# A change to a kernel

A Trainium2 kernel in Tile. Each change is traced through the code before it is run; then its result is given, and at the end why.

## The inputs

From the reference program:

~~~python
D_MODEL = 1024
BATCH = 1
SEQ = 512
DEPTH = 1
ATTN_HEADS = 8
ATTN_KV_HEADS = 2
ATTN_HEAD_DIM = 128
IDX_HEADS = 4
IDX_HEAD_DIM = 64
TOPK_MAX = 256
Q_BLOCK = 128
ROPE_THETA = 500000.0
ROPE_FRACTION = 4
SSD_EXPAND = 2
SSD_D_INNER = SSD_EXPAND * D_MODEL
SSD_HEAD_DIM = 64
SSD_HEADS = SSD_D_INNER // SSD_HEAD_DIM
SSD_GROUPS = 4
SSD_STATE = 128
SSD_CONV = 4
SSD_CHUNK = 128
SSD_CONV_CH = SSD_D_INNER + 2 * SSD_GROUPS * SSD_STATE
MEM_LEN = 256
MEM_HEADS = 4
MEM_HEAD_DIM = D_MODEL // MEM_HEADS
PEER_HEADS = 8
PEER_N_KEYS = 128
PEER_N_EXPERTS = PEER_N_KEYS * PEER_N_KEYS
PEER_KEY_DIM = 128
PEER_TOPK = 16
PEER_TOKEN_BLOCK = 128
N_BRANCHES = 2
EPS = 1e-6
IN_SPLIT_SIZES = (
    ATTN_HEADS * ATTN_HEAD_DIM,
    ATTN_KV_HEADS * ATTN_HEAD_DIM,
    ATTN_KV_HEADS * ATTN_HEAD_DIM,
    IDX_HEADS * IDX_HEAD_DIM,
    IDX_HEAD_DIM,
    IDX_HEADS,
    SSD_D_INNER,
    SSD_CONV_CH,
    SSD_HEADS,
    N_BRANCHES * D_MODEL,
)
~~~

The reference program's inputs, by name, type and shape:

~~~text
x: float32 [1, 512, 1024]
mem: float32 [1, 256, 1024]
positions: int32 [1, 512]
norm_mix_g: float32 [1, 1024]
w_in: float32 [1, 1024, 9060]
conv_w: float32 [1, 4, 1, 3072]
conv_b: float32 [1, 3072]
dt_bias: float32 [1, 32]
a_log: float32 [1, 32]
d_skip: float32 [1, 32]
ssd_norm_g: float32 [1, 2048]
w_attn_branch: float32 [1, 1024, 1024]
w_ssd_branch: float32 [1, 2048, 1024]
w_out: float32 [1, 1024, 1024]
norm_cross_g: float32 [1, 1024]
norm_mem_g: float32 [1, 1024]
w_cross_q: float32 [1, 1024, 1024]
w_cross_kv: float32 [1, 1024, 2048]
w_cross_out: float32 [1, 1024, 1024]
norm_ffn_g: float32 [1, 1024]
w_peer_q: float32 [1, 1024, 2048]
peer_sub_keys: float32 [1, 8, 2, 128, 128]
peer_u: float32 [1, 16384, 1024]
peer_v: float32 [1, 16384, 1024]
norm_final_g: float32 [1024]
~~~

## The kernel

This version passes the check below. Parts that the changes do not touch are left out, as marked.

~~~python
import math
from contextlib import ExitStack
import numpy as np
import concourse.bass as bass
import concourse.tile as tile
from concourse import mybir
from concourse._compat import with_exitstack
F32 = mybir.dt.float32
R = mybir.dt.float32r
F16 = mybir.dt.float16
BF = mybir.dt.bfloat16
I32 = mybir.dt.int32
U32 = mybir.dt.uint32
AF = mybir.ActivationFunctionType
OP = mybir.AluOpType
AX = mybir.AxisListType
PSUM = bass.MemoryType.PSUM
DRAM = bass.MemoryType.DRAM
T = 512
D = 1024
KC = 8
NEG = -1.0e38
TAKEN = -3.0e38
LIMIT = -2.0e38
EPS = 1e-6
PC = {}
# ... lines 27 to 31 left out
NPRM = _at
CC = {}
# ... lines 34 to 38 left out
NCST = _at
CH_IQ, CH_MISC, CH_K, CH_V, CH_XBC, CH_Q, CH_Z, CH_G = 0, 2, 3, 5, 7, 31, 39, 55
N_CH = 71
N_KEPT = 64
DENSE = 384
NTB = DENSE // 128
TG = 16
A8 = 8
P1G, P2G = 2, 0
NEARLY = 2
DELAY = 3
@with_exitstack
def tile_hybrid(ctx, tc, xT, memT, pos, prm, cst, win, wab, wsb, wou, wcq, wckv, wco, wpq, subk, uT, utab, vtab,
                gffn, gfin, out):
    nc = tc.nc
    V, S, G, TE, SY = nc.vector, nc.scalar, nc.gpsimd, nc.tensor, nc.sync
    const = ctx.enter_context(tc.tile_pool(name="const", bufs=1))
    dram = ctx.enter_context(tc.tile_pool(name="dram", bufs=1, space=DRAM))
    cs = const.tile([128, NCST], F32, name="cs")
    pr = const.tile([128, NPRM], F32, name="pr")
    ones = const.tile([128, 128], F32, name="ones")
    onet = const.tile([128, 1], F32, name="onet")
    zero4 = const.tile([128, 4], F32, name="zero4")
    def cc(n, w=None):
        return cs[:, CC[n]:CC[n] + (w or 128)]
    def pc(n, j=0):
        return pr[:, PC[n] + j:PC[n] + j + 1]
# ... lines 66 to 68 left out
    def split(hi, lo, src, lo_eng=None):
        S.copy(hi, src)
        return (lo_eng or V).tensor_tensor(lo, src, hi.bitcast(F32), op=OP.subtract)
    def rsqrt_small(pool, ss, n, scale):
        v = pool.tile([128, 4], F32, name="rq_v", tag="rq_v", bufs=2)[:, :n]
        yi = pool.tile([128, 4], I32, name="rq_i", tag="rq_i", bufs=2)[:, :n]
        q = pool.tile([128, 4], F32, name="rq_q", tag="rq_q", bufs=2)[:, :n]
        V.tensor_scalar(v, ss, scale, EPS, op0=OP.mult, op1=OP.add)
        V.tensor_scalar(yi, v.bitcast(I32), -0.5, 1597463007.0, op0=OP.mult, op1=OP.add)
        y = yi.bitcast(F32)
        for _ in range(3):
            V.tensor_tensor(q, y, y, op=OP.mult)
            V.scalar_tensor_tensor(q, q, -0.5, v, op0=OP.mult, op1=OP.mult)
            V.scalar_tensor_tensor(y, q, 1.5, y, op0=OP.add, op1=OP.mult)
        return y
# ... lines 84 to 88 left out
    wp = pre.enter_context(tc.tile_pool(name="wp", bufs=2))
    sl = pre.enter_context(tc.tile_pool(name="sl", bufs=6))
    pp = pre.enter_context(tc.tile_pool(name="pp", bufs=3, space=PSUM))
    def slot(name, dt=F32):
        return sl.tile([128, KC, T], dt, name=name, tag="slot")
    def psum(tag="mm", name=None):
        return pp.tile([128, 512], F32, name=name or tag, tag=tag, bufs={"mm": 3, "sm": 3, "ac": 2}[tag])
    def wtile(src, eng=None):
        raw = wp.tile([128, KC, 128], F32, name="wr", tag="wr", bufs=3)
        SY.dma_start(raw, src)
        hi = wp.tile([128, KC, 128], R, name="wh", tag="wh")
        lo = wp.tile([128, KC, 128], R, name="wl", tag="wl")
        split(hi, lo, raw, eng or G)
        return hi, lo
    def mm3(ps, w, xh, xl, n=T, m=128, first=True, last=True, late_xl=False):
        hi, lo = w
        a, b, c = (hi, xh), (hi, xl), (lo, xh)
        order = [(*p, k) for k in range(KC) for p in (a, b)] + [(*c, k) for k in range(KC)]
        if late_xl:
            order = [(*p, k) for p in (a, c, b) for k in range(KC)]
        for i, (w_, x_, k) in enumerate(order):
            TE.matmul(ps[:m, :n], w_[:, k, :m], x_[:, k, :n], start=first and i == 0,
                      stop=last and i == len(order) - 1)
    def square(src, n, eng=None):
        sq = gen("sq")[:, :n]
        if eng is None:
            S.activation(sq, src, AF.Square)
        else:
            eng.tensor_tensor(sq, src, src, op=OP.mult)
        return sq
    def sum_small(ps, sq, n, first=True, last=True):
        nb = n // 128
        if first:
            TE.matmul(ps[:, :nb], ones, zero4[:, :nb], start=True, stop=False)
        for b in range(nb):
            TE.matmul(ps[:, b:b + 1], sq[:, b * 128:(b + 1) * 128], ones[:, 0:1], start=False,
                      stop=last and b == nb - 1)
    def add_square(acc, src, n, first):
        if first:
            S.activation(acc, src, AF.Square)
        else:
            V.tensor_tensor(acc, acc, square(src, n), op=OP.add)
    def rsqrt_bc(ss, n, width):
        return bcast(rsqrt_small(const, ss[:, :n // 128], n // 128, 1.0 / width), n)
    def bcast(y, n):
        pb = psum("sm", "ps_rs")
        for b in range(n // 128):
            TE.matmul(pb[:, b * 128:(b + 1) * 128], y[:, b:b + 1].to_broadcast([128, 128]), ident,
                      start=True, stop=True)
        return pb[:, :n]
    def norm_chunk(k, src, gname, H, L, n, rs):
        t = gen("nt")[:, :n]
        V.scalar_tensor_tensor(t, src, pc(gname, k), rs, op0=OP.mult, op1=OP.mult)
        split(H[:, k, :n], L[:, k, :n], t)
    atx = ExitStack()
    at = atx.enter_context(tc.tile_pool(name="at", bufs=1))
    wkA = ExitStack()
    wk = wkA.enter_context(tc.tile_pool(name="wk", bufs=2))
    GEN = {"gen": 11}
    def gen(name, dt=F32, p=128):
        tag = name if name in GEN else "gen"
        return wk.tile([p, T], dt, name=name, tag=tag, bufs=GEN[tag])
    x_sb = slot("x_sb")
    gH, gL = slot("gH", R), slot("gL", R)
    SY.dma_start(pr, prm)
    early = []
    for k in range(KC):
        SY.dma_start(x_sb[:, k, :], xT[:, k, :])
        x_k = x_sb[:, k, :]
        if k == 1:
            early.append(wtile(win[0], V))
        S.activation(gH[:, k, :], x_k, AF.Copy, scale=pc("g_mix", k))
        V.scalar_tensor_tensor(gL[:, k, :], x_k, pc("g_mix", k), gH[:, k, :].bitcast(F32),
                               op0=OP.mult, op1=OP.subtract)
        if k == 0:
            ssx = gen("ssx")
            S.activation(ssx, x_k, AF.Square)
        else:
            G.tensor_tensor(ssx, ssx, square(x_k, T), op=OP.add)
        if k == 5:
            SY.dma_start(cs, cst)
            posi = gen("posi", I32)
            SY.dma_start(posi, bass.AP(tensor=pos.tensor, offset=pos.offset, ap=[[0, 128], [1, T]]))
    ss = psum("ac", "ss")
    early += [wtile(win[1]), wtile(win[2])]
    posf = gen("posf")
    V.tensor_copy(posf, posi)
    trig = {}
    def tables(j, nm):
        ang = gen("ang")
        kk = gen("angk")
        V.tensor_scalar(ang, posf, cs[:, CC["inv"] + j:CC["inv"] + j + 1], None, op0=OP.mult)
        V.tensor_scalar(kk, ang, 1.0 / (2 * math.pi), None, op0=OP.mult)
        V.tensor_scalar(kk, kk, 12582912.0, None, op0=OP.add)
# ... lines 183 to 186 left out
        for c in (c1, c2, c3):
            V.scalar_tensor_tensor(ang, kk, -c, ang, op0=OP.mult, op1=OP.add)
        V.tensor_scalar(ang, ang, -3.1415925, 3.1415925, op0=OP.max, op1=OP.min)
        sn = wk.tile([128, T], F32, name=f"sin_{nm}", bufs=1)
        co = wk.tile([128, T], F32, name=f"cos_{nm}", bufs=1)
        S.activation(sn, ang, AF.Sin)
        S.activation(co, ang, AF.Sin, scale=0.5)
        V.tensor_tensor(co, co, co, op=OP.mult)
        V.tensor_scalar(co, co, -2.0, 1.0, op0=OP.mult, op1=OP.add)
        trig[nm] = (co, sn)
    iq = [wk.tile([128, T], F32, name=f"iq{c}", bufs=1) for c in range(2)]
    kT = [wk.tile([128, T], F32, name=f"kT{c}", bufs=1) for c in range(2)]
    raw = []
    for c in range(4):
        if c == 3:
            early.append(wtile(win[CH_K]))
        raw.append(psum("mm", "ps_in"))
        mm3(raw[c], early[c], gH, gL)
        if c == 0:
# ... lines 206 to 214 left out
    for k in range(KC):
# ... lines 216 to 219 left out
        if k == 4:
            V.tensor_tensor(kT[0], raw[3], rs, op=OP.mult)
    tables(1, "i")
    tables(0, "q")
    def proj(ch, m=128):
        ps = psum("mm", "ps_in")
        mm3(ps, wtile(win[ch]), aH, aL, m=m)
        return ps
    def rope(ps, dst, kind, p=128):
        co, sn = trig[kind]
        if ps is not None:
            S.copy(dst[:p], ps[:p])
        t = gen("rp_t")
        blocks = [(0, 64)] if kind == "q" else [(o, o + 64) for o in range(0, p, 64)]
        for o, _ in blocks:
            V.tensor_tensor(t[o:o + 32], dst[o + 32:o + 64], sn[o + 32:o + 64], op=OP.mult)
            V.tensor_tensor(t[o + 32:o + 64], dst[o:o + 32], sn[o:o + 32], op=OP.mult)
        e = blocks[-1][1]
        V.tensor_tensor(dst[:e], dst[:e], co[:e], op=OP.mult)
        V.tensor_tensor(dst[:e], dst[:e], t[:e], op=OP.add)
    ik = wk.tile([128, T], F32, name="ik", bufs=1)
# ... lines 241 to 249 left out
    iw = wk.tile([128, 4, 4], F32, name="iw", bufs=1)
    vt = wk.tile([128, 4, 256], F32, name="vt", bufs=1)
    masks = [None] + [wk.tile([128, (b + 1) * 128], BF, name=f"mask{b}", bufs=1) for b in range(1, 4)]
    def choose():
# ... lines 254 to 257 left out
        for b in range(1, 4):
            n = (b + 1) * 128
            sc = wk.tile([128, T], F32, name="sc", tag="sc", bufs=2)
            for h in range(4):
                p0 = 64 * (h % 2)
                ps = psum("sm", "ps_ix")
                TE.matmul(ps[:, :n], iq[h // 2][p0:p0 + 64, b * 128:(b + 1) * 128], ik[p0:p0 + 64, :n],
                          start=True, stop=True)
                rl = gen("rl")
                S.activation(rl[:, :n], ps[:, :n], AF.Relu)
                if h == 0:
                    V.tensor_scalar(sc[:, :n], rl[:, :n], iw[:, b, h:h + 1], None, op0=OP.mult)
                else:
                    V.scalar_tensor_tensor(sc[:, :n], rl[:, :n], iw[:, b, h:h + 1], sc[:, :n],
                                           op0=OP.mult, op1=OP.add)
                yield
            V.tensor_tensor(sc[:, n - 128:n], sc[:, n - 128:n], cneg, op=OP.add)
            m8 = wk.tile([128, 16, 8], F32, name="m8", tag="m8", bufs=2)
            for r in range(16):
                V.max(out=m8[:, r, :], in_=sc[:, :n])
                V.match_replace(out=sc[:, :n], in_to_replace=m8[:, r, :], in_values=sc[:, :n], imm_value=TAKEN)
                yield
            V.tensor_scalar(masks[b], sc[:, :n], LIMIT, NEG, op0=OP.is_gt, op1=OP.mult)
    def steps():
        ST = at.tile([64, T], F32, name="ST")
        ab = gen("ab", p=32)
        S.activation(ab, dx, AF.Abs)
        S.activation(ab, ab, AF.Exp, scale=-1.0)
        S.activation(ab, ab, AF.Ln, bias=onet[:32])
        V.scalar_tensor_tensor(ST[0:32], dx, 0.0, ab, op0=OP.max, op1=OP.add)
        na = at.tile([32, 1], F32, name="na")
        S.activation(na, pr[:32, PC["a_log"]:PC["a_log"] + 1], AF.Exp)
        V.tensor_scalar(na, na, -1.0, None, op0=OP.mult)
        V.tensor_scalar(ST[32:64], ST[0:32], na, None, op0=OP.mult)
        yield
        ps_dt = psum("sm", "ps_dt")
        for c in range(4):
            TE.transpose(ps_dt[:, c * 64:(c + 1) * 64], ST[:, c * 128:(c + 1) * 128], ident[:64, :64])
        dtm = at.tile([128, 4, 64], F32, name="dtm")
        V.tensor_copy(dtm.rearrange("p a b -> p (a b)"), ps_dt[:, :256])
        adt = at.tile([128, 128], F32, name="adt")
        V.tensor_copy(adt.rearrange("p (a b) -> p a b", a=4), dtm[:, :, 32:64])
        yield
        ps_a = psum("sm", "ps_a")
        TE.matmul(ps_a[:, :128], tri, adt, start=True, stop=True)
        acs = at.tile([128, 4, 32], F32, name="acs")
        V.tensor_copy(acs.rearrange("p a b -> p (a b)"), ps_a[:, :128])
        one1 = at.tile([128, 128], F32, name="one1")
        V.memset(one1, 1.0)
        ps_t = psum("sm", "ps_t")
        TE.matmul(ps_t[:, :128], one1, adt, start=True, stop=True)
        dte = at.tile([128, 4, 32], F32, name="dte")
        cdec = at.tile([128, 4, 32], F32, name="cdec")
        V.tensor_tensor(dte, ps_t[:, :128].rearrange("p (a b) -> p a b", a=4), acs, op=OP.subtract)
        S.activation(dte, dte, AF.Exp)
        S.activation(cdec.rearrange("p a b -> p (a b)"), ps_t[:, :128], AF.Exp)
        yield
        ps_at = psum("sm", "ps_at")
        for c in range(4):
            TE.transpose(ps_at[:32, c * 128:(c + 1) * 128], acs[:, c, :], ident)
        acT = gen("acT", p=32)
        V.tensor_copy(acT, ps_at[:32])
        acd = dram.tile([32, T], F32, name="acd")
        SY.dma_start(acd, acT)
        made.append((dtm, acs, dte, cdec, acd))
        yield
    made = []
    stepper = steps()
    chooser = choose()
    def choose_some(n):
        for _ in range(n):
            next(chooser, None)
    for c in range(2):
        if c == 0:
            rope(None, kT[0], "q")
        else:
            rope(proj(CH_K + c), kT[c], "q")
    for c in range(2):
        ps = proj(CH_V + c)
        vT = gen("vT")
        S.copy(vT, ps)
        ps2 = psum("sm", "ps_v")
        for b in range(4):
            TE.transpose(ps2[:, b * 128:(b + 1) * 128], vT[:, b * 128:(b + 1) * 128], ident)
        S.copy(vt[:, :, c * 128:(c + 1) * 128], ps2.rearrange("p (a b) -> p a b", a=4))
    xs = [slot("xs0"), slot("xs1")]
    def xchunk(j):
        return xs[j // 8][:, j % 8, :]
    bT = [at.tile([128, T], F32, name=f"bT{g}") for g in range(4)]
    cT = [at.tile([128, T], F32, name=f"cT{g}") for g in range(4)]
    def conv(j, dst):
        ps = proj(CH_XBC + j)
        t = gen("cv")
        cw = PC["conv_w"] + 4 * j
        S.activation(t, ps, AF.Identity, bias=pc("conv_b", j), scale=pr[:, cw + 3:cw + 4])
        for k in range(1, 4):
            V.scalar_tensor_tensor(t[:, k:], ps[:, :T - k], pr[:, cw + 3 - k:cw + 4 - k], t[:, k:],
                                   op0=OP.mult, op1=OP.add)
        S.activation(dst, t, AF.Silu)
        if j:
            choose_some(3)
    zd = dram.tile([16, 128, T], F32, name="zd")
    gad = dram.tile([16, 128, T], F32, name="gad")
    def spill(ch, dst, func):
        ps = proj(ch)
        t = gen("spill")
        S.activation(t, ps, func, scale=0.5 if func == AF.Tanh else 1.0)
        S.dma_start(dst, t)
    for g in range(4):
        for j in range(4):
            conv(4 * g + j, xchunk(4 * g + j))
            spill(CH_Z + 4 * g + j, zd[4 * g + j], AF.Silu)
            if 4 * g + j:
                next(stepper, None)
        conv(16 + g, bT[g])
        conv(20 + g, cT[g])
    choose_some(100)
    dtm, acs, dte, cdec, acd = made[0]
    oH, oL = slot("oH", R), slot("oL", R)
    for h in range(8):
        kv = h // 4
        qT = gen("qT")
        rope(proj(CH_Q + h), qT, "q")
        po = psum("ac", "po")
        for b in range(4):
            n = (b + 1) * 128
            ps = psum("sm", "ps_l")
            TE.matmul(ps[:, :n], qT[:, b * 128:(b + 1) * 128], kT[kv][:, :n], start=True, stop=True)
            lg = gen("lg")
            st = wk.tile([128, 4], F32, name="st", tag="st", bufs=8)
            V.tensor_tensor_reduce(lg[:, :n], ps[:, :n], masks[b] if b else cneg, 1.0, -3.0e38, OP.add, OP.max,
                                   accum_out=st[:, 0:1])
            sc_ = 128 ** -0.5
            V.tensor_scalar(st[:, 1:2], st[:, 0:1], -sc_, None, op0=OP.mult)
            S.activation(lg[:, :n], lg[:, :n], AF.Exp, bias=st[:, 1:2], scale=sc_, accum_out=st[:, 2:3])
            V.reciprocal(st[:, 3:4], st[:, 2:3])
            V.tensor_scalar(lg[:, :n], lg[:, :n], st[:, 3:4], None, op0=OP.mult)
            pt_ps = psum("sm", "pt_ps")
            for s in range(b + 1):
                TE.transpose(pt_ps[:, s * 128:(s + 1) * 128], lg[:, s * 128:(s + 1) * 128], ident)
            pt = gen("pt")
            S.copy(pt[:, :n], pt_ps[:, :n])
            for s in range(b + 1):
                TE.matmul(po[:, b * 128:(b + 1) * 128], vt[:, s, kv * 128:(kv + 1) * 128],
                          pt[:, s * 128:(s + 1) * 128], start=s == 0, stop=s == b)
        split(oH[:, h, :], oL[:, h, :], po)
        spill(CH_G + h, gad[h], AF.Tanh)
    wkA.close()
    wkB = ExitStack()
    wk = wkB.enter_context(tc.tile_pool(name="wkb", bufs=2, reuse_waits="tile"))
    GEN.update(gen=3, z=2, th=1)
    def prep(g, c):
        cols = slice(c * 128, (c + 1) * 128)
        acb = wk.tile([128, 8, 128], F32, name="acb", tag="acb")
        SY.dma_start(acb, bass.AP(tensor=acd.tensor, offset=acd.offset + g * 8 * T + c * 128,
                                  ap=[[0, 128], [T, 8], [1, 128]]))
        ea = None
        if c > 0:
            ea = wk.tile([128, 4, 128], F32, name="ea", tag="ea")
            for u in range(2):
                SY.dma_start(ea[64 * u:64 * u + 64],
                             bass.AP(tensor=acd.tensor, offset=acd.offset + (g * 8 + u) * T + c * 128,
                                     ap=[[0, 64], [2 * T, 4], [1, 128]]))
        pcb = psum("sm", "pcb")
        TE.matmul(pcb[:, :128], bT[g][:, cols], cT[g][:, cols], start=True, stop=True)
        if c < 3:
            TE.transpose(pcb[:, 128:256], bT[g][:, cols], ident)
        px = psum("sm", "px")
        for j in range(4):
            TE.transpose(px[:, j * 128:(j + 1) * 128], xchunk(4 * g + j)[:, cols], ident)
        E = wk.tile([128, 8, 128], F32, name="E", tag="E")
        for h in range(8):
            V.tensor_scalar(E[:, h, :], acb[:, h, :], acs[:, c, g * 8 + h:g * 8 + h + 1], 0.0,
                            op0=OP.subtract, op1=OP.min)
        cbm = wk.tile([128, 128], F32, name="cbm", tag="cbm")
        V.tensor_tensor(cbm, pcb[:, :128], tri, op=OP.mult)
        S.activation(E, E, AF.Exp)
        xdt = wk.tile([128, 8, 64], F32, name="xdt", tag="xdt")
        V.tensor_tensor(xdt, px.rearrange("p (h d) -> p h d", h=8),
                        dtm[:, c, g * 8:g * 8 + 8, None].to_broadcast([128, 8, 64]), op=OP.mult)
        if c > 0:
            S.activation(ea, ea, AF.Exp)
        bt = xde = None
        if c < 3:
            bt = wk.tile([128, 128], F32, name="bt", tag="bt")
            S.copy(bt, pcb[:, 128:256])
            xde = wk.tile([128, 8, 64], F32, name="xde", tag="xde")
            G.tensor_tensor(xde, xdt, dte[:, c, g * 8:g * 8 + 8, None].to_broadcast([128, 8, 64]), op=OP.mult)
        G.tensor_tensor(E[:, :5], E[:, :5], cbm[:, None, :].to_broadcast([128, 5, 128]), op=OP.mult)
        V.tensor_tensor(E[:, 5:], E[:, 5:], cbm[:, None, :].to_broadcast([128, 3, 128]), op=OP.mult)
        return E, xdt, ea, bt, xde
    def finish(g, c, made, state):
        E, xdt, ea, bt, xde = made
        cols = slice(c * 128, (c + 1) * 128)
        yt = wk.tile([128, 4, 128], F32, name="yt", tag="yt")
        if c > 0:
            pf = psum("sm", "pf")
            for j in range(4):
                TE.matmul(pf[:, j * 128:(j + 1) * 128], state[:, j * 128:(j + 1) * 128], cT[g][:, cols],
                          start=True, stop=True)
            V.tensor_tensor(yt, pf.rearrange("p (a b) -> p a b", a=4), ea, op=OP.mult)
        ns = None
        if c < 3:
            pst = psum("ac", "pst")
            TE.matmul(pst, bt, xde.rearrange("p h d -> p (h d)"), start=True, stop=True)
            ns = wk.tile([128, 512], F32, name="state", tag="state")
            if c == 0:
                S.copy(ns, pst)
            else:
                V.tensor_tensor(ns.rearrange("p (h d) -> p h d", h=8), state.rearrange("p (h d) -> p h d", h=8),
                                cdec[:, c, g * 8:g * 8 + 8, None].to_broadcast([128, 8, 64]), op=OP.mult)
                V.tensor_tensor(ns, ns, pst, op=OP.add)
        py = psum("ac", "py")
        for j in range(4):
            for u in range(2):
                TE.matmul(py[64 * u:64 * u + 64, j * 128:(j + 1) * 128], xdt[:, 2 * j + u, :],
                          E[:, 2 * j + u, :], start=True, stop=True)
        if c > 0:
            V.tensor_tensor(yt, yt, py.rearrange("p (a b) -> p a b", a=4), op=OP.add)
        else:
            S.copy(yt, py.rearrange("p (a b) -> p a b", a=4))
        for j in range(4):
            xc = xchunk(4 * g + j)[:, cols]
            V.scalar_tensor_tensor(xc, xc, pc("d_skip", 4 * g + j), yt[:, j, :], op0=OP.mult, op1=OP.add)
        return ns
    ssy = const.tile([128, T], F32, name="ssy", tag="rsf")
    def ygate(m):
        z = gen("z")
        SY.dma_start(z, zd[m])
        y = xchunk(m)
        (V if m >= 12 else G).tensor_tensor(y, y, z, op=OP.mult)
        add_square(ssy, y, T, m == 0)
    def attn_out(m):
        th = gen("th")
        SY.dma_start(th, gad[m])
        psa = psum("mm", "psa")
        mm3(psa, wtile(wab[m]), oH, oL)
        V.scalar_tensor_tensor(t1[:, m, :], th, 1.0, psa, op0=OP.add, op1=OP.mult)
    def mem_chunk(k):
        me = wk.tile([128, 256], F32, name="me", tag="me", bufs=2)
        SY.dma_start(me, memT[:, k, :])
        return me
    todo = [(g, c) for g in range(4) for c in range(4)]
    made = prep(0, 0)
    state = None
    for i, (g, c) in enumerate(todo):
        nxt = prep(*todo[i + 1]) if i < 15 else None
        if i < 8:
            spill(CH_G + 8 + i, gad[8 + i], AF.Tanh)
        else:
            if i == 8:
# ... lines 509 to 511 left out
                ssm = at.tile([128, 256], F32, name="ssm")
# ... lines 513 to 516 left out
            if i == 12:
                ps = psum("sm", "ss_m")
                sum_small(ps, ssm, 256)
                rsm = at.tile([128, 256], F32, name="rsm")
# ... lines 521 to 523 left out
            if i >= 13:
                for k in range(3 * i - 39, min(KC, 3 * i - 36)):
                    norm_chunk(k, mem_chunk(k), "g_mem", meH, meL, 256, rsm)
        state = finish(g, c, made, state)
        made = nxt
        if g > 0:
            ygate(4 * g - 4 + c)
# ... lines 531 to 534 left out
    tp = right.enter_context(tc.tile_pool(name="tp", bufs=1, side="right", reuse_waits="tile"))
    s2 = pre.enter_context(tc.tile_pool(name="s2", bufs=2, reuse_waits="tile"))
    def slot2(name, dt=F32):
        return s2.tile([128, KC, T], dt, name=name, tag="slot2")
    wkC = ExitStack()
    wk = wkC.enter_context(tc.tile_pool(name="wkc", bufs=2, reuse_waits="tile"))
    GEN.clear()
    GEN["gen"] = 8
    yH, yL = [None, None], [None, None]
    yH[0], yL[0] = slot2("yH0", R), slot2("yL0", R)
    def ysplit(m):
        y = xchunk(m)
        hi, lo = yH[m // 8][:, m % 8, :], yL[m // 8][:, m % 8, :]
        S.activation(hi, y, AF.Copy, scale=pc("g_ssd", m))
        V.scalar_tensor_tensor(lo, y, pc("g_ssd", m), hi.bitcast(F32), op0=OP.mult, op1=OP.subtract)
    yH[1], yL[1] = slot("yH1", R), slot("yL1", R)
    kkv = slot("kkv")
    kkT = kkv[:, :, 0:256]
    def mem_kv(m):
        ps = psum("mm", "ps_kv")
        mm3(ps, wtile(wckv[m]), meH, meL, n=256)
        if m < 8:
            S.copy(kkT[:, m, :], ps[:, :256])
        else:
            vT = gen("vvT")[:, :256]
            S.copy(vT, ps[:, :256])
            ps2 = psum("sm", "ps_vv")
            for i in range(2):
                TE.transpose(ps2[:, i * 128:(i + 1) * 128], vT[:, i * 128:(i + 1) * 128], ident)
            V.tensor_copy(kkv[:, m - 8, 256:512], ps2[:, :256])
    split_order = [8, 9, 10, 11, 0, 1, 2, 3, 4, 5, 6, 7, 12, 13, 14, 15]
    for m in range(12):
        mem_kv(m)
        for _ in range(2 if m < 4 else 1):
# ... lines 569 to 572 left out
        if m == 10:
            rsy = const.tile([128, T], F32, name="rsy", tag="rsf")
            S.copy(rsy, rsqrt_bc(ps, T, 2 * D))
    mH, mL = slot("mH", R), slot("mL", R)
    for m in range(8):
        th = gen("th2")
        SY.dma_start(th, gad[8 + m])
        pss = psum("mm", "pss")
        for i in range(2):
            mm3(pss, wtile(wsb[m, i]), yH[i], yL[i], first=i == 0, last=i == 1)
        V.scalar_tensor_tensor(th, th, 1.0, rsy, op0=OP.add, op1=OP.mult)
        V.tensor_tensor(th, th, pss, op=OP.mult)
        V.tensor_tensor(th, th, t1[:, m, :], op=OP.add)
        S.activation(mH[:, m, :], th, AF.Copy, scale=0.5)
        V.scalar_tensor_tensor(mL[:, m, :], th, 0.5, mH[:, m, :].bitcast(F32), op0=OP.mult, op1=OP.subtract)
    h1 = tp.tile([128, KC, T], F32, name="h1")
    ss = psum("ac", "ss")
    sh = const.tile([128, T], F32, name="sh1", tag="rsf")
    cH, cL = slot("cH", R), slot("cL", R)
    for m in range(8):
        xr = gen("xr")
        SY.dma_start(xr, xT[:, m, :])
        ps = psum("mm", "ps_o")
        mm3(ps, wtile(wou[m]), mH, mL)
        V.tensor_tensor(h1[:, m, :], ps, xr, op=OP.add)
        S.activation(cH[:, m, :], h1[:, m, :], AF.Copy, scale=pc("g_cross", m))
        V.scalar_tensor_tensor(cL[:, m, :], h1[:, m, :], pc("g_cross", m), cH[:, m, :].bitcast(F32),
                               op0=OP.mult, op1=OP.subtract)
        if m < 7:
            add_square(sh, h1[:, m, :], T, m == 0)
        else:
            sum_small(ss, sh, T, True, False)
            sum_small(ss, square(h1[:, m, :], T), T, False, True)
    rs = wk.tile([128, T], F32, name="rs_c", bufs=1)
    S.copy(rs, rsqrt_bc(ss, T, D))
# ... lines 608 to 610 left out
    for h in range(4):
        qc = wk.tile([128, 2, T], F32, name="qc", tag="qc", bufs=2)
# ... lines 613 to 616 left out
        pt = wk.tile([128, 2, T], F32, name="ptc", tag="ptc", bufs=1)
        for b in range(4):
# ... lines 619 to 622 left out
            st = wk.tile([128, 4], F32, name="stc", tag="stc", bufs=8)
            V.tensor_reduce(st[:, 0:1], ps[:, :256], axis=AX.X, op=OP.max)
            V.tensor_scalar(st[:, 1:2], st[:, 0:1], -1.0 / 16, None, op0=OP.mult)
            p = gen("pc_")[:, :256]
            S.activation(p, ps[:, :256], AF.Exp, bias=st[:, 1:2], scale=1.0 / 16, accum_out=st[:, 2:3])
            V.reciprocal(st[:, 3:4], st[:, 2:3])
            V.tensor_scalar(p, p, st[:, 3:4], None, op0=OP.mult)
            ps2 = psum("sm", "ps_cp")
            for i in range(2):
                TE.transpose(ps2[:, i * 128:(i + 1) * 128], p[:, i * 128:(i + 1) * 128], ident)
            V.tensor_copy(pt[:, :, b * 128:(b + 1) * 128], ps2[:, :256].rearrange("p (a b) -> p a b", a=2))
            if h == 3 and b % 2 == 0:
                mem_kv(14 + b // 2)
        for i in range(2):
            ps = psum("sm", "ps_co")
            for mc in range(2):
                TE.matmul(ps, kkv[:, 2 * h + i, 256 + mc * 128:384 + mc * 128], pt[:, mc, :],
                          start=mc == 0, stop=mc == 1)
            split(xH[:, 2 * h + i, :], xL[:, 2 * h + i, :], ps)
    ss = psum("ac", "ss")
    sh = const.tile([128, T], F32, name="sh2", tag="rsf")
    for m in range(8):
        ps = psum("mm", "ps_h2")
# ... lines 646 to 649 left out
        else:
            sum_small(ss, sh, T, True, False)
            sum_small(ss, square(h1[:, m, :], T), T, False, True)
    y = rsqrt_small(const, ss[:, :4], 4, 1.0 / D)
    wkC.close()
    pre.close()
    pw = ctx.enter_context(tc.tile_pool(name="pw", bufs=1, reuse_waits="tile"))
    fH = pw.tile([128, KC, T], R, name="fH")
    fL = pw.tile([128, KC, T], R, name="fL")
    htm = pw.tile([128, 4, D], F32, name="htm")
    afg = pw.tile([128, D], F32, name="afg")
    acc = pw.tile([128, D], F32, name="acc")
    gidx = pw.tile([128, 128], I32, name="gidx")
    gwt = pw.tile([128, 128], F32, name="gwt")
    gdot = pw.tile([128, 128], F32, name="gdot")
    up = ctx.enter_context(tc.tile_pool(name="up", bufs=2, reuse_waits="tile"))
    gp = ctx.enter_context(tc.tile_pool(name="gp", bufs=7, reuse_waits="tile"))
    wd = dram.tile([DENSE // TG, 128, 128 * TG], F32, name="wd")
    gd = dram.tile([N_KEPT, 128, DENSE], F32, name="gd")
    pq = ctx.enter_context(tc.tile_pool(name="pq", bufs=3, space=PSUM, reuse_waits="tile"))
    def psum(tag="mm", name=None):
        return pq.tile([128, 512], F32, name=name or tag, tag=tag, bufs={"mm": 2, "sm": 6}[tag])
    se2 = ExitStack()
    sq = se2.enter_context(tc.tile_pool(name="sq", bufs=2, reuse_waits="tile"))
    slA, slB, slW = (sq.tile([128, 4, 128], F32, name=n, bufs=1) for n in ("slA", "slB", "slW"))
    for k in range(KC):
        h2 = h1[:, k, :]
        ps = psum("sm", "ps_h")
# ... lines 678 to 681 left out
    for k in range(KC):
        t = gp.tile([128, D], F32, name="ft", tag="gr")[:, :T]
        V.scalar_tensor_tensor(t, h1[:, k, :], pc("g_ffn", k), rsf, op0=OP.mult, op1=OP.mult)
        split(fH[:, k, :], fL[:, k, :], t, G if k % 2 else V)
    gb = gp.tile([128, D], F32, name="gb", tag="gr")
# ... lines 687 to 690 left out
    sp = se1.enter_context(tc.tile_pool(name="sp", bufs=2, side="right", reuse_waits="tile"))
    sk = sp.tile([128, 16, 128], F32, name="sk", bufs=1)
    SY.dma_start(sk, subk)
    io16 = sp.tile([128, 16], F16, name="io16", bufs=1)
    V.tensor_copy(io16, cc("iota")[:, 0:16])
    io8 = sq.tile([128, 128, 8], F16, name="io8", bufs=1)
    V.tensor_copy(io8, cc("iota")[:, :, None].to_broadcast([128, 128, 8]))
    lo_eng = [G]
    kept = [0]
    def wtile(src, tag):
        raw = up.tile([128, KC, 128], F32, name=tag + "r", tag=tag + "r")
        load = SY.dma_start(raw, src)
        if kept[0] < N_KEPT:
            last_load[0] = load
        hi = up.tile([128, KC, 128], R, name=tag + "h", tag=tag + "h")
        lo = up.tile([128, KC, 128], R, name=tag + "l", tag=tag + "l")
        lo_ = split(hi, lo, raw, lo_eng[0])
        if lo_eng[0] is G:
            last_lo[0] = lo_
        return hi, lo
    KEEP = [(a % A8) < 4 for a in range(128)]
    kept_at = [a for a in range(128) if KEEP[a]]
    last_lo, last_ml, last_load = [None], [None], [None]
    def layer1(a):
        hi, lo = wtile(uT[a], "u")
        ps = psum("mm", "ps_u")
        mm3(ps, (hi, lo), fH, fL, n=DENSE)
        g = up.tile([128, DENSE], F32, name="ga", tag="ga")
        S.activation(g, ps[:, :DENSE], AF.Gelu)
        return g
    def keep_some(n):
        for _ in range(n):
            if kept[0] < N_KEPT:
                S.dma_start(gd[kept[0]], layer1(kept_at[kept[0]]))
                kept[0] += 1
    def gather_u(k):
        r = gp.tile([128, D], F32, name="gr", tag="gr")
        G.indirect_dma_start(out=r[:], out_offset=None, in_=utab[:, :],
                             in_offset=bass.IndirectOffsetOnAxis(ap=gidx[:, k:k + 1], axis=0))
        return lambda: V.scalar_tensor_tensor(r, r, 1.0, afg, op0=OP.mult, op1=OP.mult,
                                              accum_out=gdot[:, k:k + 1])
    def gather_act(h):
        hs = slice(h * 16, (h + 1) * 16)
        S.activation(gdot[:, hs], gdot[:, hs], AF.Gelu)
        V.tensor_tensor(gwt[:, hs], gwt[:, hs], gdot[:, hs], op=OP.mult)
    def gather_v(k):
        r = gp.tile([128, D], F32, name="gr", tag="gr")
        G.indirect_dma_start(out=r[:], out_offset=None, in_=vtab[:, :],
                             in_offset=bass.IndirectOffsetOnAxis(ap=gidx[:, k:k + 1], axis=0))
        if k == 0:
            return lambda: V.tensor_scalar(acc, r, gwt[:, 0:1], None, op0=OP.mult)
        return lambda: V.scalar_tensor_tensor(acc, r, gwt[:, k:k + 1], acc, op0=OP.mult, op1=OP.add)
    gq = []
    for h in range(8):
        for k in range(16):
            gq.append((gather_u, h * 16 + k, h))
        for k in range(16):
            gq.append((gather_v, h * 16 + k, h))
    gq = gq[::-1]
    due = [[] for _ in range(DELAY)]
    def gather_some(n, heads=8):
        for f in due.pop(0):
            if last_ml[0] is None:
                f()
            else:
                with tc.issue_after(last_ml[0].ins):
                    f()
        due.append([])
        for _ in range(n):
            if gq and gq[-1][2] < heads:
                f, a, h = gq.pop()
                with tc.issue_after(last_lo[0].ins):
                    due[-1].append(f(a))
                if f is gather_u and a % 16 == 15:
                    due[-1].append(lambda: gather_act(h))
    order = [3, 0, 1, 2]
    for h in range(8):
        sS = sp.tile([128, 2, 4, 128], F32, name="sS", tag="sS")
        for p in range(2):
            ps = psum("mm", "ps_q")
            mm3(ps, wtile(wpq[2 * h + p], "u"), fH, fL, late_xl=h + p == 0)
            qy = sp.tile([128, T], F32, name="qy", tag="qy")
            S.copy(qy, ps)
            ps = psum("sm", "ps_s")
            for b in range(4):
                TE.matmul(ps[:, b * 128:(b + 1) * 128], qy[:, b * 128:(b + 1) * 128], sk[:, 2 * h + p, :],
                          start=True, stop=True)
            S.copy(sS[:, p, :, :], ps.rearrange("p (a b) -> p a b", a=4))
        tv = sp.tile([128, 4, 2, 16], F32, name="tv", tag="tv")
        ti = sp.tile([128, 4, 2, 16], U32, name="ti", tag="ti")
        cv = sp.tile([128, 4, 16], F32, name="cv", tag="cv")
        ci = sp.tile([128, 4, 16], U32, name="ci", tag="ci")
# ... lines 783 to 792 left out
        ca = sp.tile([128, 4, 64], F32, name="ca", tag="ca")
        for at_, i0, ni, nj in ((0, 0, 1, 16), (16, 1, 3, 8), (40, 4, 4, 4), (56, 8, 8, 1)):
            V.tensor_tensor(ca[:, :, at_:at_ + ni * nj].rearrange("p b (i j) -> p b i j", i=ni),
                            tv[:, :, 0, i0:i0 + ni, None].to_broadcast([128, 4, ni, nj]),
                            tv[:, :, 1, None, 0:nj].to_broadcast([128, 4, ni, nj]), op=OP.add)
        for b in order:
            c_ = ca[:, b, :]
# ... lines 800 to 804 left out
        ij = sp.tile([128, 2, 4, 16], F32, name="ij", tag="ij")
        fi, fj = ij[:, 0], ij[:, 1]
        sh = sp.tile([128, 2, 4, 16], U32, name="sh", tag="sh")
        u = sp.tile([128, 4, 16], F32, name="u", tag="u")
# ... lines 809 to 812 left out
        V.tensor_scalar(fi, u, -1.0, 0.0, op0=OP.add, op1=OP.max)
        V.scalar_tensor_tensor(u, fi, 1.0, fi, op0=OP.min, op1=OP.add)
        V.tensor_scalar(fj, fi, 4.0, 24.0, op0=OP.mult, op1=OP.add)
        V.scalar_tensor_tensor(u, u, 8.0, fj, op0=OP.mult, op1=OP.min)
        V.scalar_tensor_tensor(u, fi, 48.0, u, op0=OP.add, op1=OP.min)
        V.tensor_tensor(fj, ci, u, op=OP.subtract)
        tf = sp.tile([128, 4, 2, 16], F16, name="tf", tag="tf")
        V.tensor_copy(tf, ti)
        oh = sp.tile([128, 2, 4, 16, 16], F16, name="oh", tag="oh")
        ohf = oh.rearrange("p a b s j -> p (a b s) j")
        S.copy(ohf, ij.rearrange("p a b s -> p (a b s)")[:, :, None].to_broadcast([128, 128, 16]))
        V.tensor_tensor(ohf, ohf, io16[:, None, :].to_broadcast([128, 128, 16]), op=OP.is_equal)
        for p, sl_ in ((0, slA), (1, slB)):
            o = oh[:, p]
            V.tensor_tensor(o, o, tf[:, :, p, None, :].to_broadcast([128, 4, 16, 16]), op=OP.mult)
            for w in (8, 4, 2):
                V.tensor_tensor(o[:, :, :, 0:w], o[:, :, :, 0:w], o[:, :, :, w:2 * w], op=OP.add)
            V.tensor_tensor(sl_[:, :, h * 16:(h + 1) * 16], o[:, :, :, 0], o[:, :, :, 1], op=OP.add)
        ex = sp.tile([128, 4, 16], F32, name="ex", tag="ex")
        V.tensor_tensor(ex, cv, cv[:, :, 0:1].to_broadcast([128, 4, 16]), op=OP.subtract)
        S.activation(ex, ex, AF.Exp)
        sm = sp.tile([128, 4], F32, name="sm_", tag="sm_")
        V.tensor_reduce(sm, ex, axis=AX.X, op=OP.add)
        V.reciprocal(sm, sm)
        V.tensor_tensor(slW[:, :, h * 16:(h + 1) * 16], ex, sm[:, :, None].to_broadcast([128, 4, 16]), op=OP.mult)
        hs = slice(h * 16, (h + 1) * 16)
        V.scalar_tensor_tensor(gidx[:, hs], slA[:, 3, hs], 128.0, slB[:, 3, hs], op0=OP.mult, op1=OP.add)
        V.tensor_copy(gwt[:, hs], slW[:, 3, hs])
    se1.close()
    vp = ctx.enter_context(tc.tile_pool(name="vp", bufs=1, side="right", reuse_waits="tile"))
    def turned(b):
        eT = []
        for i, sl_ in enumerate((slA, slB, slW)):
            ps = psum("sm", "ps_e")
            TE.transpose(ps[:, :128], sl_[:, b, :], ident)
            if i < 2:
                e = sq.tile([128, 128], F16, name=f"e{i}", tag=f"e{i}")
                V.tensor_copy(e, ps[:, :128])
                eT.append(e)
            else:
                wf = sq.tile([128, 128], F32, name="wf", tag="wf")
                V.tensor_scalar(wf, ps[:, :128], 32768.0, None, op0=OP.mult)
                wh = sq.tile([128, 128], F16, name="whh", tag="whh")
                wl = sq.tile([128, 128], F16, name="wll", tag="wll")
                V.tensor_copy(wh, wf)
                V.tensor_tensor(wl, wf, wh, op=OP.subtract)
                eT += [wh, wl]
        return eT
    nxt = turned(0)
    for b in range(NTB):
        eT = nxt
        for g in range(128 // TG):
            if g == 5 and b + 1 < NTB:
                nxt = turned(b + 1)
            stg = sq.tile([128, 128, TG], F32, name="stg", tag="stg")
            for u in range(TG // 8):
                t0 = g * TG + u * 8
                def bc(i):
                    return eT[i][:, None, t0:t0 + 8].to_broadcast([128, 128, 8])
                oa = sq.tile([128, 128, 8], F16, name="oa", tag="oa", bufs=3)
                ob = sq.tile([128, 128, 8], F16, name="ob", tag="ob")
                obh = sq.tile([128, 128, 8], F16, name="obh", tag="obh", bufs=3)
                obl = sq.tile([128, 128, 8], F16, name="obl", tag="obl", bufs=3)
# ... lines 876 to 879 left out
                for q in range(2):
                    ps = psum("sm", "ps_w")
                    for i in range(4):
                        t = q * 4 + i
                        TE.matmul(ps[:, i * 128:(i + 1) * 128], obh[:, :, t], oa[:, :, t], start=True, stop=False)
                        TE.matmul(ps[:, i * 128:(i + 1) * 128], obl[:, :, t], oa[:, :, t], start=False, stop=True)
                    S.activation(stg[:, :, u * 8 + q * 4:u * 8 + q * 4 + 4].rearrange("b a t -> b t a"),
                                 ps.rearrange("b (t a) -> b t a", t=4), AF.Copy, scale=1.0 / 32768)
            S.dma_start(wd[b * (128 // TG) + g], stg.rearrange("b a t -> b (a t)"))
            keep_some(2 if b * 8 + g < NEARLY else 1)
# ... lines 890 to 892 left out
    mp = ctx.enter_context(tc.tile_pool(name="mp", bufs=2, reuse_waits="tile"))
    yo = [[psum("sm", f"yo{b}{i}") for i in range(2)] for b in range(NTB)]
    def layer2(a, g, W8):
        raw = vp.tile([128, D], F32, name="vr", tag="vr", bufs=3)
        with tc.issue_after(last_load[0].ins):
            SY.dma_start(raw, vtab[a * 128:(a + 1) * 128, :])
        vh = vp.tile([128, D], R, name="vh", tag="vh", bufs=3)
        vl = vp.tile([128, D], R, name="vl", tag="vl", bufs=3)
        last_lo[0] = split(vh, vl, raw, G)
        ai = a % A8
        mf = mp.tile([128, DENSE], F32, name="mf", tag="mf", bufs=3)
        V.tensor_tensor(mf.rearrange("p (g t) -> p g t", t=TG), g.rearrange("p (g t) -> p g t", t=TG),
                        W8[:, :, ai * TG:(ai + 1) * TG], op=OP.mult)
        mh = mp.tile([128, DENSE], R, name="mh", tag="mh", bufs=3)
        ml = mp.tile([128, DENSE], R, name="ml", tag="ml", bufs=3)
        last_ml[0] = split(mh, ml, mf)
        return mh, ml, vh, vl
    def sum_up(a, parts, blocks):
        mh, ml, vh, vl = parts
        passes = ((mh, vh), (ml, vh), (mh, vl))
        for p, (m, v) in enumerate(passes):
            for b in blocks:
                for i in range(2):
                    TE.matmul(yo[b][i], m[:, b * 128:(b + 1) * 128], v[:, i * 512:(i + 1) * 512],
                              start=a == seq[0] and p == 0, stop=a == seq[-1] and p == 2)
    def load_w(j):
        W8 = mp.tile([128, DENSE // TG, A8 * TG], F32, name="W8", tag="W8")
        SY.dma_start(W8, bass.AP(tensor=wd.tensor, offset=wd.offset + j * A8 * TG,
                                 ap=[[128 * TG, 128], [128 * 128 * TG, DENSE // TG], [1, A8 * TG]]))
        n = sum(KEEP[j * A8:(j + 1) * A8])
        gk = mp.tile([128, 4, DENSE], F32, name="gk", tag="gk")
        SY.dma_start(gk[:, :n], bass.AP(tensor=gd.tensor, offset=gd.offset + sum(KEEP[:j * A8]) * 128 * DENSE,
                                        ap=[[DENSE, 128], [128 * DENSE, n], [1, DENSE]]))
        return W8, gk
    gf = mp.tile([128, D], F32, name="gf", bufs=1)
    SY.dma_start(gf, gfin)
    def block_out(b, parts):
        st = mp.tile([128, 2], F32, name="stf", tag="stf")
        j = gp.tile([128, D], F32, name="gj", tag="gr")
        for i in range(2):
            hb = htm[:, b, i * 512:(i + 1) * 512]
            V.tensor_tensor(hb, hb, parts[i], op=OP.add)
            S.activation(j[:, i * 512:(i + 1) * 512], hb, AF.Square, accum_out=st[:, i:i + 1])
        V.tensor_tensor(st[:, 0:1], st[:, 0:1], st[:, 1:2], op=OP.add)
        y = rsqrt_small(const, st[:, 0:1], 1, 1.0 / D)
        if b < NTB - 1:
            hb = htm[:, b, :]
            G.tensor_tensor(hb, hb, gf, op=OP.mult)
            S.activation(hb, hb, AF.Copy, scale=y)
            SY.dma_start(out[b * 128:(b + 1) * 128, :], hb)
            return
# ... lines 944 to 963 left out
    final = []
    for i, a in enumerate(seq):
        if a // A8 not in loaded:
            loaded[a // A8] = load_w(a // A8)
# ... lines 968 to 979 left out
        else:
            final.append((a, parts))
        gather_some(int(credit))
        credit -= int(credit)
# ... lines 984 to 1005 left out
def _wt(w):
    k, m = w.shape
    return w.reshape(k // 128, 128, m // 128, 128).transpose(2, 1, 0, 3)
def kernel(**inputs):
# ... lines 1010 to 1016 left out
    def heads(i, d):
        h = d // 8
        at = list(range(0, h)) + list(range(2 * h, 32 + h)) + list(range(h, 2 * h)) + list(range(32 + h, d))
        p = part(i)
        return p.reshape(D, -1, d)[:, :, at].reshape(p.shape)
    win = np.concatenate([heads(3, 64), heads(4, 64), part(8), part(5), np.zeros((D, 28), w.dtype),
                          heads(1, 128), part(2), part(7), heads(0, 128), part(6), part(9)], axis=1)
    prm = np.zeros((128, NPRM), np.float32)
    def put(name, a):
        a = np.asarray(a)
        prm[:a.shape[0], PC[name]:PC[name] + a.shape[1]] = a
# ... lines 1028 to 1062 left out
    for n, a in arrays.items():
        a = np.ascontiguousarray(a)
        feed[n] = a
        args.append(nc.dram_tensor(n, a.shape, mybir.dt.from_np(a.dtype), kind="ExternalInput").ap())
    args.append(nc.dram_tensor("out", (T, D), F32, kind="ExternalOutput").ap())
# ... lines 1068 to 1072 left out
~~~

## The check

Each version is built for the chip and then run in the instruction-level simulator with its race detector on. The run must end, and the outputs must be finite and agree with the reference within bounds. A version can fail by a data race, a semaphore race, a deadlock, NaN or inf, wrong values, a read of memory that it has not written, or a refusal by the build. The simulator fills memory that was never written with NaN and refuses most reads of bytes that still belong to an earlier tile. Tile gives a tile its slot at its first write; tiles of one tag take their slots in the order in which the code first writes them, while other ready work may be reordered; a deadlock over slots is found when the kernel is built.

## Change 1, to the kernel above

~~~diff
--- before.py
+++ after.py
@@ -144,7 +144,7 @@
     at = atx.enter_context(tc.tile_pool(name="at", bufs=1))
     wkA = ExitStack()
     wk = wkA.enter_context(tc.tile_pool(name="wk", bufs=2))
-    GEN = {"gen": 11}
+    GEN = {"gen": 12}
     def gen(name, dt=F32, p=128):
         tag = name if name in GEN else "gen"
         return wk.tile([p, T], dt, name=name, tag=tag, bufs=GEN[tag])
@@ -302,6 +302,8 @@
         TE.matmul(ps_a[:, :128], tri, adt, start=True, stop=True)
         acs = at.tile([128, 4, 32], F32, name="acs")
         V.tensor_copy(acs.rearrange("p a b -> p (a b)"), ps_a[:, :128])
+        nacs = at.tile([128, 4, 32], F32, name="nacs")
+        V.tensor_scalar(nacs.rearrange("p a b -> p (a b)"), ps_a[:, :128], -1.0, None, op0=OP.mult)
         one1 = at.tile([128, 128], F32, name="one1")
         V.memset(one1, 1.0)
         ps_t = psum("sm", "ps_t")
@@ -319,7 +321,7 @@
         V.tensor_copy(acT, ps_at[:32])
         acd = dram.tile([32, T], F32, name="acd")
         SY.dma_start(acd, acT)
-        made.append((dtm, acs, dte, cdec, acd))
+        made.append((dtm, acs, nacs, dte, cdec, acd))
         yield
     made = []
     stepper = steps()
@@ -372,36 +374,53 @@
         conv(16 + g, bT[g])
         conv(20 + g, cT[g])
     choose_some(100)
-    dtm, acs, dte, cdec, acd = made[0]
+    dtm, acs, nacs, dte, cdec, acd = made[0]
     oH, oL = slot("oH", R), slot("oL", R)
-    for h in range(8):
-        kv = h // 4
+    att_scale = 128 ** -0.5
+    def q_head(h):
         qT = gen("qT")
         rope(proj(CH_Q + h), qT, "q")
-        po = psum("ac", "po")
+        return qT
+    def scores(h, qT):
+        rows = []
         for b in range(4):
             n = (b + 1) * 128
             ps = psum("sm", "ps_l")
-            TE.matmul(ps[:, :n], qT[:, b * 128:(b + 1) * 128], kT[kv][:, :n], start=True, stop=True)
+            TE.matmul(ps[:, :n], qT[:, b * 128:(b + 1) * 128], kT[h // 4][:, :n], start=True, stop=True)
             lg = gen("lg")
             st = wk.tile([128, 4], F32, name="st", tag="st", bufs=8)
             V.tensor_tensor_reduce(lg[:, :n], ps[:, :n], masks[b] if b else cneg, 1.0, -3.0e38, OP.add, OP.max,
                                    accum_out=st[:, 0:1])
-            sc_ = 128 ** -0.5
-            V.tensor_scalar(st[:, 1:2], st[:, 0:1], -sc_, None, op0=OP.mult)
-            S.activation(lg[:, :n], lg[:, :n], AF.Exp, bias=st[:, 1:2], scale=sc_, accum_out=st[:, 2:3])
+            V.tensor_scalar(st[:, 1:2], st[:, 0:1], -att_scale, None, op0=OP.mult)
+            S.activation(lg[:, :n], lg[:, :n], AF.Exp, bias=st[:, 1:2], scale=att_scale, accum_out=st[:, 2:3])
+            rows.append((n, lg, st))
+        for n, lg, st in rows:
             V.reciprocal(st[:, 3:4], st[:, 2:3])
             V.tensor_scalar(lg[:, :n], lg[:, :n], st[:, 3:4], None, op0=OP.mult)
+        return rows
+    def turn(rows):
+        pts = []
+        for n, lg, _ in rows:
             pt_ps = psum("sm", "pt_ps")
-            for s in range(b + 1):
+            for s in range(n // 128):
                 TE.transpose(pt_ps[:, s * 128:(s + 1) * 128], lg[:, s * 128:(s + 1) * 128], ident)
             pt = gen("pt")
             S.copy(pt[:, :n], pt_ps[:, :n])
+            pts.append(pt)
+        return pts
+    qT = q_head(0)
+    for h in range(8):
+        rows = scores(h, qT)
+        if h < 7:
+            qT = q_head(h + 1)
+        pts = turn(rows)
+        spill(CH_G + h, gad[h], AF.Tanh)
+        po = psum("ac", "po")
+        for b, pt in enumerate(pts):
             for s in range(b + 1):
-                TE.matmul(po[:, b * 128:(b + 1) * 128], vt[:, s, kv * 128:(kv + 1) * 128],
+                TE.matmul(po[:, b * 128:(b + 1) * 128], vt[:, s, (h // 4) * 128:(h // 4 + 1) * 128],
                           pt[:, s * 128:(s + 1) * 128], start=s == 0, stop=s == b)
         split(oH[:, h, :], oL[:, h, :], po)
-        spill(CH_G + h, gad[h], AF.Tanh)
     wkA.close()
     wkB = ExitStack()
     wk = wkB.enter_context(tc.tile_pool(name="wkb", bufs=2, reuse_waits="tile"))
@@ -426,12 +445,11 @@
         for j in range(4):
             TE.transpose(px[:, j * 128:(j + 1) * 128], xchunk(4 * g + j)[:, cols], ident)
         E = wk.tile([128, 8, 128], F32, name="E", tag="E")
+        V.tensor_tensor(E, acb, acs[:, c, g * 8:g * 8 + 8, None].to_broadcast([128, 8, 128]), op=OP.min)
         for h in range(8):
-            V.tensor_scalar(E[:, h, :], acb[:, h, :], acs[:, c, g * 8 + h:g * 8 + h + 1], 0.0,
-                            op0=OP.subtract, op1=OP.min)
+            S.activation(E[:, h, :], E[:, h, :], AF.Exp, bias=nacs[:, c, g * 8 + h:g * 8 + h + 1])
         cbm = wk.tile([128, 128], F32, name="cbm", tag="cbm")
         V.tensor_tensor(cbm, pcb[:, :128], tri, op=OP.mult)
-        S.activation(E, E, AF.Exp)
         xdt = wk.tile([128, 8, 64], F32, name="xdt", tag="xdt")
         V.tensor_tensor(xdt, px.rearrange("p (h d) -> p h d", h=8),
                         dtm[:, c, g * 8:g * 8 + 8, None].to_broadcast([128, 8, 64]), op=OP.mult)
@@ -443,8 +461,7 @@
             S.copy(bt, pcb[:, 128:256])
             xde = wk.tile([128, 8, 64], F32, name="xde", tag="xde")
             G.tensor_tensor(xde, xdt, dte[:, c, g * 8:g * 8 + 8, None].to_broadcast([128, 8, 64]), op=OP.mult)
-        G.tensor_tensor(E[:, :5], E[:, :5], cbm[:, None, :].to_broadcast([128, 5, 128]), op=OP.mult)
-        V.tensor_tensor(E[:, 5:], E[:, 5:], cbm[:, None, :].to_broadcast([128, 3, 128]), op=OP.mult)
+        V.tensor_tensor(E, E, cbm[:, None, :].to_broadcast([128, 8, 128]), op=OP.mult)
         return E, xdt, ea, bt, xde
     def finish(g, c, made, state):
         E, xdt, ea, bt, xde = made
~~~

### Trace

1. The hunks, in order.
- `GEN = {"gen": 12}`: tag "gen" of the first `wk` pool gains one slot of T×4 = 2048 B per partition.
- `nacs`: a new `at` tile [128,4,32] F32, 512 B, written by V from `ps_a[:, :128]`.
- `made.append` and the unpack of `made[0]`: six names instead of five.
- Attention: split into `q_head`, `scores` and `turn`. The next head's query is projected between scores and transposes, and `spill` moves ahead of the `po` matmuls. Tags gen, st, sm, mm, ac.
- `prep`: eight subtract/min operations and one Exp become one broadcast `min` and eight Exps with bias `nacs`.
- `prep`: the G/V product over 5 and 3 heads becomes one V product over 8.

2. Space in the first `wk` phase, in bytes.
- `sl`: 6×16384 = 98304.
- `wp`: 3×4096 + 2×4096 + 2×4096 = 28672.
- `at`, printed tiles: ST 2048, na 32, dtm 1024, six tiles of 512 (adt, acs, nacs, one1, dte, cdec) 3072, bT and cT 16384, ssm and rsm 2048. Sum 24608.
- `wk`: gen 24576, trig 8192, iq 4096, kT 4096, ik 2048, iw 64, vt 4096, masks 512+768+1024 = 2304, sc 4096, m8 1024, st 8×32 = 256. Sum 54848.
- Together 206432, before `const`.

3. `const` is partly unseen, since NCST and NPRM are left out. The printed uses suggest about 514 columns of `cs` (2080 B) and 190 of `pr` (768 B). With ones 512, small tiles 64, rq tiles 192 and the rsf tag 2048, that is about 5664. The total is about 212096, against about 208 KiB by the Trainium skill's page "SBUF — State Buffer". About 700 B remain.
Can `const` be much larger? The later, unchanged phase bounds it if `at` is closed by then (the close is not printed): sl 98304, wp 28672, s2 32768, h1 16384, and wkC 16384+2048+8192+4096+256 = 30976. Sum 207104, so `const` is at most about 5888. That still leaves 672 B in step 2.
The producers of `dx` and `rs` are in left-out lines. If either has its own 2 KiB tile in `wk` or `at`, the sum passes the limit. If they use tag gen or the rsf tag, it fits. This stays open as a risk and is not a shown fault.

4. Space in the second `wk` phase. wkB holds gen, z and th 6×2048 = 12288, acb 8192, ea 4096, E 8192, cbm 1024, xdt 4096, bt 1024, xde 4096, yt 4096, state 4096, me 2048: 53248. With 98304 + 28672 + 24608 + 5888 the sum is 210720. The extra 512 B of `nacs` fits by the printed tiles.

5. Is `nacs` written before it is read? The stepper's third step writes `acs` and then `nacs` from the same `ps_a`, both on V, after the `tri` matmul. `ps_a` has both as accessors, so its slot is not released before the second read. One PSUM input, F32 output to SBUF: legal. The third step runs long before `made[0]` is taken, because `next(stepper, None)` is called 15 times and the generator needs 5. The tuple order `(dtm, acs, nacs, dte, cdec, acd)` is the same in both places.

6. Head 0 in the attention loop. `q_head(0)` writes a gen tile qT and a gen tile rp_t. `scores` makes four rows: ps_l in sm, lg in gen, st. sm has 3 buffers, so the fourth ps_l needs the first released. Its only reader is the `tensor_tensor_reduce` of row 0, which precedes it in code. The Exp writes `st[:, 2:3]`; the second loop reads it for `reciprocal` under the same row tuple, so each lg is scaled by its own sum.

7. Can the gen ring close a cycle? Tiles per head in first-write order: lg×4, next qT, rp_t, pt×4, spill, which is 11. Longest lives:
- lg of row 0 to its transposes in `turn`: lg×3, qT and rp_t intervene. Distance under 8.
- qT(1) is last read by row 3's score matmul of head 1. The writes between are rp_t, pt×4, spill and lg×3 or ×4, so at most 10 tiles after it against 12 slots.
- pt of row 0 to the `po` matmul: three more pt and one spill.
No tile waits on a reader placed after the waiting tile's own need. At h = 7 no new qT is made and the rest drains.

8. st: 8 slots, four per head. Head 1's four take the other four, and head 2's wait on head 0's normalisation, which is earlier code. Closed.

9. PSUM. `psum("ac", "po")` is now taken after `spill`; nothing else in the loop takes ac, and two buffers exist. mm alternates the query projection and the gate projection; the first is read by rope's `S.copy`, the second by the Tanh, each before the third later mm tile is needed. In `po`, group b starts at `start=s == 0` and finishes at `stop=s == b` before group b+1 starts. The page "PSUM — Partial Sum Buffer" says a start clears bits over the bank and not data, so finished columns stay.

10. Head indices: `kT[h // 4]` and `(h // 4) * 128` reproduce the old kv at h = 3 and h = 4. At h = 3 the line `qT = q_head(h + 1)` makes head 4's query and `scores(4, qT)` uses `kT[1]`. `rows` binds n, so `range(n // 128)` gives 1, 2, 3, 4. Transposes read exactly the written columns of lg, and `po` reads pt only up to column n. No unwritten bytes are read.

11. The decay. Old: exp(min(acb − acs, 0)). New: min(acb, acs) followed by exp(x + nacs) with nacs = −acs. Since min(acb, acs) − acs = min(acb − acs, 0), the exponent is never positive and no inf arises. The "ScalarE: Activation LUTs" page gives the affine as one fused step with a single rounding and permits a [128,1] pointer bias. The column `g * 8 + h` reaches 31 at g = 3, inside 32.
Where acb = acs = a the sum is exactly 0.

12. Broadcast shapes: `acs[:, c, g*8:g*8+8, None]` to [128,8,128] matches acb and E. The `cbm` product over `E` covers all 8 heads after the eight Exps, and Tile orders it by the overlap on E. cbm is written by V just before use. Removing the G half removes only its own waits; `finish` reads E after V's product.

13. Weighing. The values agree algebraically, slots drain, and every new read has a writer. The riskiest new access is the Exp bias read of `nacs` by S, closed by the tracked V write in `steps`. The leading risk is a build refusal for space, with only about 700 B found free and two producers unseen. No printed line shows the overflow, so the forecast is that the version passes.

Verdict before the run: it passes the check (chance of passing: 77 in 100).

### Result

The version passed the check. It also gave the right result on a Trainium2 chip.

## Why change 1 passed

A near version produced NaN or inf:

~~~text
NonfiniteError: dt.float32@acb_3356_set:[[1024, 128], [1, 128]]_acted has 121 nonfinite elements, 0.738525390625%
~~~

From that version to this one:

~~~diff
--- before.py
+++ after.py
@@ -322,5 +322,5 @@
         acd = dram.tile([32, T], F32, name="acd")
         SY.dma_start(acd, acT)
-        made.append((dtm, nacs, dte, cdec, acd))
+        made.append((dtm, acs, nacs, dte, cdec, acd))
         yield
     made = []
@@ -375,5 +375,5 @@
         conv(20 + g, cT[g])
     choose_some(100)
-    dtm, nacs, dte, cdec, acd = made[0]
+    dtm, acs, nacs, dte, cdec, acd = made[0]
     oH, oL = slot("oH", R), slot("oL", R)
     att_scale = 128 ** -0.5
@@ -446,6 +446,7 @@
             TE.transpose(px[:, j * 128:(j + 1) * 128], xchunk(4 * g + j)[:, cols], ident)
         E = wk.tile([128, 8, 128], F32, name="E", tag="E")
+        V.tensor_tensor(E, acb, acs[:, c, g * 8:g * 8 + 8, None].to_broadcast([128, 8, 128]), op=OP.min)
         for h in range(8):
-            S.activation(E[:, h, :], acb[:, h, :], AF.Exp, bias=nacs[:, c, g * 8 + h:g * 8 + h + 1])
+            S.activation(E[:, h, :], E[:, h, :], AF.Exp, bias=nacs[:, c, g * 8 + h:g * 8 + h + 1])
         cbm = wk.tile([128, 128], F32, name="cbm", tag="cbm")
         V.tensor_tensor(cbm, pcb[:, :128], tri, op=OP.mult)
@@ -461,5 +462,5 @@
             xde = wk.tile([128, 8, 64], F32, name="xde", tag="xde")
             G.tensor_tensor(xde, xdt, dte[:, c, g * 8:g * 8 + 8, None].to_broadcast([128, 8, 64]), op=OP.mult)
-        V.scalar_tensor_tensor(E, E, 1.0, cbm[:, None, :].to_broadcast([128, 8, 128]), op0=OP.min, op1=OP.mult)
+        V.tensor_tensor(E, E, cbm[:, None, :].to_broadcast([128, 8, 128]), op=OP.mult)
         return E, xdt, ea, bt, xde
     def finish(g, c, made, state):
~~~

The place most easily broken is the masked half of the decay. `acs` is a running sum of terms that are never positive, since `na` is minus an exponential and `ST[0:32]` is a softplus. Where a column of `acb` precedes the row, `acb` minus `acs` is therefore at or above zero and can be large. `V.tensor_tensor(E, acb, ...op=OP.min)` caps it first, so the Exp with bias `nacs` sees min(acb, acs) − acs, which is never above zero. Both tiles come from the same `ps_a`, and negation is exact.

The near version fed `acb` straight to the Exp and capped afterwards with `op0=OP.min` against 1.0. Its message names the `acb` tile, access `[[1024, 128], [1, 128]]`: one head's 128 by 128 slice. 121 of 16384 elements is the printed 0.738525390625%. The deciding rule is the stated check, under which inf on the way fails; the late cap cannot undo it. By arithmetic that cap would turn inf into 1 before the product with `cbm`; how the near version fares on a chip was not run.

The longer attention pipeline holds because a head takes 11 tiles of tag gen, and `qT` has at most 10 later ones before its last read, against 12 slots.

The trace in hindsight. Step 11 decided it: it showed the exponent never positive because the `min` precedes the Exp. It did not name the masked half as where the cap acts, but its identity covers it.

Step 5 is false in "the generator needs 5": `steps()` has four `yield` lines and `made.append` runs in the fourth call; 15 calls still suffice. The other sums recount correctly, 206432, 207104 and 210720 bytes among them.

Step 3 rested on guessed widths of `cs` and `pr` and on the unprinted producers of `dx` and `rs`; the successful build settles that the space fits. The pass also bears out the slot reasoning of step 7 in the build, and the reported chip run gave the right result.

To carry over. When a clamp and an exponential are reordered or fused through a bias, check the largest exponent over the masked elements too, because a cap or a zero mask applied after the Exp does not prevent an inf on the way.
